# A change to a kernel

A Trainium2 kernel in raw Bass. Each change is traced through the code before it is run; then its result is given, and at the end why.

## The inputs

From the reference program:

~~~python
D_MODEL = 1024
BATCH = 1
SEQ = 512
DEPTH = 1
D_MIX = D_MODEL
D_LRU = D_MIX // 2
LRU_HEADS = 8
LRU_HEAD_DIM = D_LRU // LRU_HEADS
CONV_WIDTH = 4
LRU_C = 8.0
D_FOURIER = D_MIX - D_LRU
FOURIER_GROUPS = 4
FOURIER_GROUP_DIM = D_FOURIER // FOURIER_GROUPS
D_IN_PROJ = 2 * D_LRU + D_FOURIER
N_EXPERTS = 16
CAPACITY_FACTOR = 2
D_FF_EXPERT = 2 * D_MODEL
EPS = 1e-6
CHUNK = 64
LEFT_CHUNKS = 8
BAND_CHUNKS = LEFT_CHUNKS + 1
BAND = BAND_CHUNKS * CHUNK
N_HEADS = 8
HEAD_DIM = 64
ATTN_WIDTH = N_HEADS * HEAD_DIM
MAX_REL = 128
N_REL = CHUNK + MAX_REL
ATTN_SCALE = 1.0 / math.sqrt(HEAD_DIM)
NEG_INF = -1e30
SSM_WIDTH = 512
SSM_GROUP = 16
SSM_GROUPS = SSM_WIDTH // SSM_GROUP
SSM_STATE = 64
DT_MIN = 0.001
DT_MAX = 0.1
NORM_EPS = 1e-6
IN_COLS = 4 * ATTN_WIDTH + 2 * SSM_WIDTH + 2 * D_MODEL
SPLITS = list(np.cumsum([ATTN_WIDTH, ATTN_WIDTH, ATTN_WIDTH, ATTN_WIDTH, SSM_WIDTH, SSM_WIDTH, D_MODEL])[:])
_drawn_inputs = setup_inputs
def setup_inputs(seed=0):
    out = dict(first_inputs(seed))
    for name, value in second_inputs(seed + 1).items():
        if name != "x":
            out[name + "_2"] = value
    return out
def setup_inputs(seed=0):
    import zlib
    import numpy as np
    out = dict(_drawn_inputs(seed))
    spreads = {}
    factors = {'norm1_g': 3.136,
     'conv_b': 2.914,
     'lru_ba_f': 8.0,
     'lru_bx_f': 8.0,
     'lru_ba_b': 8.0,
     'lru_bx_b': 8.0,
     'norm2_g': 3.665,
     'normf_g': 2.712,
     'norm_gain_2': 8.0,
     'rel_bias_2': 8.0,
     'ssm_a_re_2': 64.0,
     'ssm_a_im_2': 64.0,
     'ssm_log_dt_2': 64.0,
     'ssm_b_re_2': 64.0,
     'ssm_b_im_2': 64.0,
     'ssm_c_re_2': 64.0,
     'ssm_c_im_2': 64.0,
     'b_glu_2': 53.947,
     'gate_bias_2': 40.359,
     'final_gain_2': 7.792}
    for name, (base, spread) in spreads.items():
        noise = np.random.default_rng([zlib.crc32(name.encode()), seed]).standard_normal(out[name].shape)
        drawn = base * np.exp(spread * noise) if base else spread * noise
        out[name] = __import__('jax').numpy.asarray(drawn.astype(out[name].dtype))
    for name, factor in factors.items():
        out[name] = (out[name] * factor).astype(out[name].dtype)
    return out
~~~

## The kernel

This version passes the check below. Parts that the changes do not touch are left out, as marked.

~~~python
from contextlib import ExitStack
import numpy as np
import concourse.bass as bass
from concourse import mybir
f32, f32r = mybir.dt.float32, mybir.dt.float32r
ALU = mybir.AluOpType
ACT = mybir.ActivationFunctionType
AX = mybir.AxisListType.X
P = 128
S = 512
D = 1024
TT = S // P
KT = D // P
LRU = D // 2
CT = LRU // P
CONV = 4
CONV_LEFT = CONV // 2
NE = 16
CAP = 2 * S // NE
FF = 2 * D
EPS = 1e-6
GELU_C = 0.7978845608028654
GELU_A = 0.044715
# ... lines 24 to 41 left out
UNIT = 2048
RING = 12
RING2 = 3
B1_UNITS = 12
WIDE = 2 * UNIT
# ... lines 47 to 54 left out
TINY = -float(np.finfo(np.float32).tiny)
# ... lines 56 to 59 left out
MOE_END = B1_UNITS + NE * E_UNITS
COLS = [("g1", KT), ("g2", KT), ("gb2", KT), ("conv_w", CONV * CT), ("conv_b", CT),
# ... lines 62 to 73 left out
class Jobs:
    def __init__(self, bank_full, unit_used):
        self.bank_full, self.unit_used = bank_full, unit_used
        self.uses, self.told, self.of, self.turn = [0] * 8, [0] * 8, {}, 0
    def add(self, name, bank=None, unit=None):
# ... lines 79 to 84 left out
        else:
            end = (self.unit_used, unit + 1)
        self.of[name] = (bank, self.uses[bank], end)
# ... lines 88 to 94 left out
def build(nc, x, cols_d, cst_d, wbd_d, w_in, dft_s, earlier_d, w_out, w_gate, w_up, w_down, gf_d, w_in2, relp,
          bc_d, w_glu, w_ao, w_so, w_out2, gfin_d, out, u_dram, y_dram, x_dram, l_dram):
    with ExitStack() as ctx:
        base = (nc.sbuf_base + 31) // 32 * 32
        ends = {}
        def area(name, off, *shape, parts=P, dtype=f32):
            n = int(np.prod(shape))
            assert off >= 0 and off + n <= SBUF, (name, off + n)
            ends[name] = off + -(-n // 8) * 8
            v = nc.alloc_sbuf_tensor_at(name, [P, n], dtype, offset=base + 4 * off)[0:parts, :]
            if len(shape) == 1:
                return v
            letters = "abcd"[:len(shape)]
            return v.rearrange(f"p ({' '.join(letters)}) -> p {' '.join(letters)}",
                               **dict(zip(letters[1:], shape[1:])))
# ... lines 110 to 115 left out
        wide = [area(f"wide{s}", s * WIDE, WIDE) for s in range(WIDE_RING)]
        xres = area("xres", RING * UNIT, TT, D)
        nrm = area("nrm", ends["xres"], TT, D)
        hT = area("hT", ends["nrm"], KT, S)
        hT_hi = area_r("hT_hi", ends["nrm"], KT, S)
        hT_lo = area_r("hT_lo", ends["xres"], KT, S)
        added, turned_rows = nrm, xres
        hT_lo2 = area_r("hT_lo2", RING * UNIT, KT, S)
        extra = area("extra", ends["xres"], WIDE)
        cols = area("cols", ends["hT"], NCOLS)
        cst = area("cst", ends["cols"], NCST)
        stat = area("stat", ends["cst"], 64)
        hbias = area("hbias", ends["stat"], 3 * KT)
        eps = stat[:, 63:64]
        slot_row = area("slot_row", ends["hbias"], 1, dtype=mybir.dt.uint32)
        Z = ends["slot_row"]
        ident, dft, slotrow = cst[:, 0:P], cst[:, P:3 * P], cst[:, 3 * P:3 * P + CAP]
        group_of = cst[:, 3 * P + CAP:NCST]
# ... lines 134 to 147 stand in the diff
        hi_b1 = [ring_r[9], ring_r[5], ring_r[11], area_r("hi_out", ends["nrm"] + CT * S, UNIT)]
        mix_hi = [hT_hi[:, g, :] for g in range(CT)] + [area_r(f"mix_hi{g}", 3 * UNIT + g * S, S) for g in range(CT)]
        mix_lo = area_r("mix_lo", Z, 2 * CT, S)
        hi_dft = area_r("hi_dft", ends["gt"], NDFT)
        fold = area("fold", ends["hi_dft"], CT, HALF)
        sin_part = area("sin_part", ends["hi_dft"], CT, HB)
        swapped = area("swapped", max(ends["fold"], ends["sin_part"]), S)
        gate_bias = area("gate_bias", ends["swapped"], 4 * CT)
        kpos = area("kpos", ends["gate_bias"], 2 * CT)
        kneg = area("kneg", ends["kpos"], 2 * CT)
        four_hi = area_r("four_hi", 0, 2, 2, CT, P)
        four_lo = area_r("four_lo", ends["four_hi"], 2, 2, CT, P)
        mid_hi = area_r("mid_hi", ends["four_lo"], CT, P)
        mid_lo = area_r("mid_lo", ends["mid_hi"], CT, P)
        aff = area("aff", Z, TT, NE + 2)
        posT = area("posT", ends["aff"], TT, NE + 2)
        sel = area("sel", ends["posT"], TT, CAP)
        gsel = area("gsel", ends["sel"], TT, 2, CAP)
# ... lines 166 to 180 left out
        lent = area("lent", ends["xinT"], WIDE)
        assert ends["lent"] == ends["eo"]
        first_rows = area("first_rows", ends["gsel"], 512)
        early = [area(f"early{EARLY - 1}", ends["nrm"], WIDE)]
        early += [last_early, area("early0", ends["eo"], WIDE)]
# ... lines 186 to 196 left out
        att_a = area("att_a", ends["xres"], 10 * P)
# ... lines 198 to 203 left out
        pT = area("pT", Z, 10 * P)
        gfin = area("gfin", Z, D)
# ... lines 206 to 251 left out
        unit_used = sem("unit_used")
# ... lines 253 to 262 left out
        square_sum, root_mean, normed = sem("square_sum"), sem("root_mean"), sem("normed")
# ... lines 264 to 266 left out
        swap_in, decay_ready, gate_squared = sem("swap_in"), sem("decay_ready"), sem("gate_squared")
        conv_ready, acts_ready, m2_ready, root_ready, lru_done = (
            sem("conv_ready"), sem("acts_ready"), sem("m2_ready"), sem("root_ready"), sem("lru_done"))
        gelu_in, gelu_tanh, gt_free = sem("gelu_in"), sem("gelu_tanh"), sem("gt_free")
        soft_in, soft_out, aff_ready, pos_ready = (
            sem("soft_in"), sem("soft_out"), sem("aff_ready"), sem("pos_ready"))
        earlier_in, sel_ready, gsel_ready, tanh_ready, act_ready = (
            sem("earlier_in"), sem("sel_ready"), sem("gsel_ready"), sem("tanh_ready"), sem("act_ready"))
# ... lines 275 to 295 left out
        jobs = Jobs(bank_full, unit_used)
        for k in range(KT):
            jobs.add(f"xT{k}", k)
        order_b1 = [("in", 0), ("in", 1), ("in", 2), ("in", 3), ("lru", 0), ("in", 4), ("in", 5), ("lru", 1), ("in", 6),
                    ("in", 7), ("lru", 2), ("in", 8)] + [("four", c) for c in range(2)] + [("mid", 0)] + [
            ("in", 9), ("in", 10), ("lru", 3)] + [("mix", g) for g in range(CT)] + [("in", 11)]
# ... lines 302 to 304 left out
        for what, n in order_b1:
# ... lines 306 to 310 left out
            elif what == "lru":
                for i in range(4):
                    jobs.add(f"lru{n}_{i}", unit=W_LRU if (n, i) == (CT - 1, 3) else None)
# ... lines 314 to 318 left out
        for o in range(8):
            jobs.add(f"out{o}", unit=B1_UNITS - 1 if o == 7 else None)
# ... lines 321 to 403 left out
        last_of = {s: B1_UNITS + max(n for n in range(E_UNITS, NE * E_UNITS) if place(n) % MOE_RING == i)
                   for i, s in enumerate(FIRST)}
        loads_b1 = [sum(slot_of(u) == s for u in range(B1_UNITS)) for s in range(RING)]
# ... lines 407 to 415 left out
        split_units = [*in_units[:5], W_DFT, in_units[5], *range(8, B1_UNITS), *range(M, M + 30)]
        split_tiles = [f"{n}{k}" for n, w in (("xT", KT), ("four", 2), ("mix", CT), ("lru", CT), ("yT", KT), ("za", CT), ("y", CT),
# ... lines 418 to 427 left out
        def high_stands(eng, tile):
            eng.wait_ge(hi_ready, split_tiles.index(tile) + 1)
        def both_stand(eng, tile):
            if tile in jobs.of:
                was_read(eng, tile)
            else:
                eng.wait_ge(lo_ready, in_sbuf.index(tile) + 1)
# ... lines 435 to 450 left out
        def _(sp):
            def load(unit, src, inner):
                s = slot_of(unit)
                if unit >= MOE_END:
# ... lines 455 to 457 left out
                    sp.wait_ge(unit_used, last + 1)
                    if v == SLOT8_BACK:
                        sp.wait_ge(*jobs.end(f"pv{PAIRS - 1}"))
                sp.dma_start(view(unit, inner), src).then_inc(ring_full[s], 16)
            for t in range(TT):
                sp.dma_start(xres[:, t, :], x[t * P:(t + 1) * P, :]).then_inc(x_in[t], 16)
            w_in_k = w_in.rearrange("(k p) n -> p k n", p=P)
            top_rows, rest_rows = slice(0, KT // 2), slice(KT // 2, KT)
            sp.dma_start(view(0, 256)[:, top_rows, :], w_in_k[:, top_rows, 0:256]).then_inc(ring_full[0], 16)
            sp.dma_start(view(0, 256)[:, rest_rows, :], w_in_k[:, rest_rows, 0:256]).then_inc(rest_in, 16)
# ... lines 468 to 472 left out
            sp.dma_start(ring[W_DFT][:, 0:NDFT], dft_s).then_inc(ring_full[W_DFT], 16)
            w_out_m = w_out.rearrange("(m p) n -> p m n", p=P)
            load(8, w_out_m[:, 4:6, :], D)
            sp.wait_ge(unit_used, 5)
            load(9, w_out_m[:, 6:8, :], D)
            load(10, w_out_m[:, 0:2, :], D)
            def load_halves(e, m, dst, arrived, i):
# ... lines 480 to 485 left out
                sp.wait_ge(half_used[i], 1)
                sp.dma_start(dst[:, 0:UNIT], src[:, 0:UNIT]).then_inc(half_full[i], 16)
                sp.wait_ge(unit_used, B1_UNITS + i + 1)
                sp.dma_start(dst[:, UNIT:WIDE], src[:, UNIT:WIDE]).then_inc(arrived, 16)
            def load_expert(e, m, dst, arrived, parts=False):
                if m < KT:
                    w, j = (w_gate, w_up)[m % 2], m // 2
                    src = w[bass.ds(e, 1), 2 * j * P:(2 * j + 2) * P, :].rearrange("a (p i) n -> p (a i n)", i=2)
                else:
                    j = m - KT
                    src = w_down[bass.ds(e, 1), 4 * j * P:(4 * j + 4) * P, :].rearrange("a (p i) n -> p (a i n)", i=4)
                    if parts and j == 2:
                        sp.dma_start(dst[:, 0:2 * D], src[:, 0:2 * D]).then_inc(down_rows[2], 16)
                        dst, src = dst[:, 2 * D:], src[:, 2 * D:]
                    elif parts:
                        sp.dma_start(dst[:, 0:2 * D], src[:, 0:2 * D]).then_inc(down_rows[0], 16)
                        sp.dma_start(dst[:, 2 * D:3 * D], src[:, 2 * D:3 * D]).then_inc(down_rows[1], 16)
                        dst, src = dst[:, 3 * D:], src[:, 3 * D:]
                sp.dma_start(dst, src).then_inc(arrived, 16)
            def load_first(n):
                q = place(n)
                load_expert(0, n, moe_ring[q], moe_full[q])
            sp.wait_ge(unit_used, 7)
            load_first(0)
            sp.wait_ge(unit_used, 8)
# ... lines 511 to 518 stand in the diff
            load_first(2)
            sp.wait_ge(unit_used, 10)
            load_first(3)
            load_first(4)
            sp.wait_ge(unit_used, 11)
            load_first(6)
            sp.wait_ge(unit_used, B1_UNITS)
            load_first(7)
            sp.wait_ge(*jobs.end("logitT"))
            load_first(9)
            sp.wait_ge(*jobs.end("logits"))
            load_expert(0, LENT, lent, lent_full)
            load_halves(0, E_UNITS - 1, moe_ring[0], moe_full[0], 0)
            def load_turn(i, first=False, final=False):
                for r in range(TURN):
                    for m in range(E_UNITS):
                        n = (r + 1) * E_UNITS + m
                        q = place(n)
                        if first and q == MOE_RING + 1:
                            load_halves(r + 1, m, moe_ring[1], moe_full[1], 1)
                            continue
                        if first:
                            sp.wait_ge(unit_used, B1_UNITS + before_in_ring[q - MOE_RING] + 1)
                        else:
                            sp.wait_ge(unit_used, i * (TURN * E_UNITS) + (B1_UNITS + n - MOE_RING + 1))
# ... lines 544 to 546 left out
            with sp.Fori(1, NE // TURN - 1) as i:
# ... lines 548 to 551 left out
            for u, c in enumerate(order):
# ... lines 553 to 557 left out
                if u == RING2 - 1:
                    for t in range(TT):
                        sp.wait_ge(between, t + 1)
                        sp.dma_start(x_dram[t * P:(t + 1) * P, :], added[:, t, :]).then_inc(x_saved, 16)
            sp.wait_ge(x_saved, 16 * TT)
            sp.wait_ge(slot_x2_out, 16)
            sp.wait_ge(*jobs.end(f"pv{PAIRS - 1}"))
            sp.dma_start(added, x_dram.rearrange("(t p) n -> p t n", p=P)).then_inc(x_back, 16)
# ... lines 566 to 568 left out
            for i in range(4):
                load(MOE_END + 26 + i, w_out2.rearrange("(m p) n -> p m n", p=P)[:, 2 * i:2 * i + 2, :], D)
            for o in range(2 * TT):
                t, h = o // 2, slice(o % 2 * 512, o % 2 * 512 + 512)
                sp.wait_ge(final_ready, o + 1)
                sp.dma_start(out[t * P:(t + 1) * P, h], added[:, t, h]).then_inc(stored, 16)
            sp.wait_ge(stored, 16 * 2 * TT)
        @block.tensor
        def _(pe):
# ... lines 578 to 602 left out
            def project(name, w, c0, rows, kn, tiles=None):
                if tiles is None:
                    b = start(name)
                for k in range(kn):
                    if tiles is not None:
                        both_stand(pe, f"{tiles}{k}")
# ... lines 609 to 613 left out
            def top_first(unit, names, tiles, low, order):
# ... lines 615 to 617 left out
                for k, ns in [(one, (0,)), (two, (0,)), (one, (1,)), (two, (1,))] + [(k, (0, 1)) for k in order[2:]]:
                    high_stands(pe, f"{tiles}{k}")
# ... lines 620 to 632 left out
                for n, name in enumerate(names):
                    for k in order:
                        both_stand(pe, f"{tiles}{k}")
# ... lines 636 to 638 left out
            def turned(t):
                for h in range(2):
                    b = start(f"xb{t}_{h}")
                    for q in range(4):
                        k = 4 * h + q
                        last = pe.transpose(b[:, q * P:(q + 1) * P], xres[:, t, k * P:(k + 1) * P], ident)
# ... lines 645 to 657 left out
            def out_project(prefix, rows, unit0, ms, rows_ready, router=False):
                for u, m0 in enumerate(ms):
                    unit = unit0 + u
                    for m in range(m0, m0 + 2):
                        both_stand(pe, rows_ready(m))
                    split(unit)
                    w = both(unit, D)
# ... lines 665 to 675 left out
                    if not tail:
                        last.then_inc(unit_used, 1)
            pe.wait_ge(cst_in, 16)
            transposes("xT", 0, nrm)
            for what, n in order_b1:
# ... lines 681 to 688 left out
                elif what == "four":
                    if n == 0:
                        pe.wait_ge(folded, 2)
                    for part in range(2):
                        b = start(f"four{n}_{part}")
                        rows = (fold, mixT[:, CT:2 * CT, 0:HALF])[part]
# ... lines 695 to 698 left out
                elif what == "mid":
                    b = start("mid")
                    for g in range(CT):
                        last = pe.matmul(b[0:1, g * P:(g + 1) * P], mixT[:, CT + g, HALF:HB], dft[:, 0:P],
                                         start=True, stop=True)
                    finish("mid", last)
                elif what == "lru":
# ... lines 706 to 710 left out
                    for d in range(2):
                        one, two = start(f"lru{n}_{2 * d}"), start(f"lru{n}_{2 * d + 1}")
                        for a in range(2):
                            here, there = slice(64 * a, 64 * a + 64), slice(64 - 64 * a, 128 - 64 * a)
                            first = pe.matmul(one[here, :], wbd[here, 8 * d + n, here], conv[here, n, :],
# ... lines 716 to 718 left out
                        finish(f"lru{n}_{2 * d}", first)
                        finish(f"lru{n}_{2 * d + 1}", second)
                else:
                    if n == 0:
                        split(W_DFT)
                        for c in range(2):
                            for part in range(2):
                                both_stand(pe, f"four{c}_{part}")
                        both_stand(pe, "mid")
# ... lines 728 to 739 left out
            out_project("out", lambda m: (mix_hi[m], mix_lo[:, m, :]), 8, (4, 6, 0, 2),
                        lambda m: f"mix{m - CT}" if m >= CT else f"lru{m}", router=True)
# ... lines 742 to 764 left out
            def gather(rows=xres, b=0):
# ... lines 766 to 783 left out
            def expert(e, turn, r, final=False):
# ... lines 785 to 806 left out
                for m in range(KT):
# ... lines 808 to 818 left out
                    last.then_inc(unit_used, 1)
# ... lines 820 to 852 left out
                for j in range(4):
# ... lines 854 to 874 left out
                    last.then_inc(unit_used, 1)
# ... lines 876 to 910 left out
            for part in range(2):
                b = start(f"rows{part}")
                for t in range(TT):
                    for q in range(2):
                        last = pe.matmul(b[CAP * q:CAP * q + CAP, 0:half], sel[:, t, :],
                                         xres[:, t, 512 * q + half * part:512 * q + half * part + half],
# ... lines 917 to 939 left out
            for u in range(2):
# ... lines 941 to 950 left out
                if u == 0:
                    last.then_inc(unit_used, 1)
# ... lines 953 to 1058 left out
        def _(act_e):
            steps = [0]
            def link(ins):
                steps[0] += 1
                ins.then_inc(act_step, 1)
                act_e.wait_ge(act_step, steps[0])
            act_e.dma_start(cst, cst_d).then_inc(cst_in, 16)
            act_e.dma_start(cols, cols_d).then_inc(cols_in, 16)
            def deviations():
                act_e.wait_ge(eps_set, 1)
                act_e.activation(stat[:, 61:62], eps, ACT.Sqrt)
                for t in range(TT):
                    act_e.wait_ge(x_in[t], 16)
                    act_e.activation(nrm[:, t, :], xres[:, t, :], ACT.Square, scale=D ** -0.5,
                                     accum_out=stat[:, t:t + 1]).then_inc(square_sum, 1)
                    act_e.wait_ge(square_sum, t + 1)
                    act_e.activation(stat[:, 4 + t:5 + t], stat[:, t:t + 1], ACT.Sqrt, bias=eps).then_inc(deviation, 1)
            def scaled_hi(prefix, gain, order=range(KT)):
                for k in order:
                    full(act_e, f"{prefix}{k}")
                    tile_hi(hT_hi[:, k, :], bank[k][:, :], scale=col(gain, k))
# ... lines 1080 to 1082 left out
            def weights_hi(unit):
                loaded(act_e, unit)
                if unit == 9:
                    act_e.wait_ge(unit_used, 6)
                elif unit == 10:
                    act_e.wait_ge(unit_used, 8)
                elif unit == 11:
                    act_e.wait_ge(unit_used, 8)
                elif unit in in_units[2:]:
                    act_e.wait_ge(unit_used, in_units[in_units.index(unit) - 2] + 1)
                elif unit in (M, M + 1):
                    s = B2_HI[unit - M]
                    act_e.wait_ge(unit_used, last_of[s // 2] + 1)
                elif unit > M:
                    act_e.wait_ge(unit_used, unit - 1)
# ... lines 1098 to 1107 left out
            link(act_e.activation(kneg, kneg, ACT.Exp, scale=-1.0))
            act_e.activation(kneg, kneg, ACT.Ln, bias=1.0).then_inc(lam_ln, 1)
            act_e.wait_ge(pad_zero, 1)
            def project_out(n):
                copy_out(f"in{n}", lrux[:, n, CONV_LEFT:CONV_LEFT + S] if n < CT else mixT[:, n if n < 8 else n - 8, :])
            def gates(c):
                if c == 0:
                    act_e.wait_ge(k_ready, 1)
                for d in range(2):
                    tile = gt[:, d, :, :]
                    if c:
                        act_e.wait_ge(gt_free, c)
                    for j in range(2):
                        name = f"lru{c}_{2 * d + j}"
                        full(act_e, name)
                        read(name, act_e.activation(tile[:, j, :], bank[jobs.bank(name)][:, :], ACT.Tanh, scale=0.5,
                                                    bias=gate_bias[:, (2 * d + j) * CT + c:(2 * d + j) * CT + c + 1]))
                    was_read(act_e, f"lru{c}_{2 * d}")
                    k = CT * d + c
                    act_e.activation(tile[:, 2, :], tile[:, 0, :], ACT.Exp, scale=kpos[:, k:k + 1],
                                     bias=kpos[:, k:k + 1])
                    act_e.activation(tile[:, 3, :], tile[:, 0, :], ACT.Tanh, scale=kneg[:, k:k + 1],
                                     bias=kneg[:, k:k + 1]).then_inc(decay_ready, 1)
                    act_e.wait_ge(decay_ready, 2 * c + d + 1)
                    act_e.activation(tile[:, 0, :], tile[:, 2, :], ACT.Square).then_inc(acts_ready, 1)
            def roots_of(c):
                for d in range(2):
                    act_e.wait_ge(m2_ready, 2 * c + d + 1)
                    act_e.activation(gt[:, d, 3, :], gt[:, d, 3, :], ACT.Sqrt).then_inc(root_ready, 1)
            def sine_out(g):
                copy_out(f"sin{g}", sin_part[:, g, :], bank[jobs.bank(f"sin{g}")][:, 0:HB])
            def mix_out(g):
                was_read(act_e, f"cos{g}")
                tile_hi(mix_hi[CT + g], mixT[:, CT + g, :])
            def gelu_tanhs(c):
                act_e.wait_ge(gelu_in, c + 1)
                act_e.activation(lrux[:, c, 0:S], lrux[:, c, 0:S], ACT.Tanh, scale=GELU_C * GELU_A).then_inc(gelu_tanh, 1)
            def gate_out(c):
                project_out(8 + c)
                was_read(act_e, f"in{8 + c}")
                act_e.wait_ge(conv_ready, c + 1)
                act_e.activation(lrux[:, c, 0:S], mixT[:, c, :], ACT.Square).then_inc(gate_squared, 1)
            project_out(0)
            project_out(1)
            weights_hi(2)
            project_out(2)
            project_out(3)
            weights_hi(3)
            gates(0)
            roots_of(0)
            project_out(4)
            project_out(5)
            weights_hi(4)
            gates(1)
            project_out(6)
            project_out(7)
            roots_of(1)
            weights_hi(W_DFT)
            weights_hi(7)
            gates(2)
            gate_out(0)
            for c in range(2):
                for part in range(2):
# ... lines 1171 to 1182 left out
            mix_out(0)
            mix_out(1)
            roots_of(3)
            mix_out(2)
            mix_out(3)
            weights_hi(9)
            gate_out(3)
            for c in range(CT):
                gelu_tanhs(c)
            weights_hi(10)
            for c in range(CT):
                act_e.wait_ge(lru_done, c + 1)
                tile_hi(mix_hi[c], mixT[:, c, :])
            weights_hi(11)
            for t in range(TT):
                def turned_out(hs):
                    for h in hs:
                        name = f"xb{t}_{h}"
# ... lines 1201 to 1218 stand in the diff
            copy_out("scoreT", score, bank[jobs.bank("scoreT")][0:NE, :])
            half = CAP * 4
            for part in range(2):
                copy_out(f"rows{part}", first_rows[:, half * part:half * part + half],
                         bank[jobs.bank(f"rows{part}")][:, 0:half])
            full(act_e, "posT")
            read("posT", act_e.activation(posT[:, :, 0:NE], bank[jobs.bank("posT")][:, 0:TT * NE].rearrange("p (t e) -> p t e", t=TT),
                                          ACT.Copy))
            def expert(e, final=False):
                def filled(b, n):
                    act_e.wait_ge(bank_full[b], e * EF[b] + (moe_told[b] + n + 1))
                if final:
                    for t in range(TT):
                        b = SCATTER[2 * t + 1]
                        act_e.wait_ge(bank_read[b], e * EU[b] + moe_uses[b])
                        if t:
                            act_e.wait_ge(x_sums, t)
                        act_e.activation(flat(act), added[:, t, :], ACT.Square, scale=D ** -0.5,
# ... lines 1237 to 1240 left out
                        act_e.activation(flat(actT), turned_rows[:, t, :], ACT.Square, scale=D ** -0.5,
                                         accum_out=stat[:, 32 + t:33 + t]).then_inc(gained_sums, 1)
                act_e.wait_ge(unit_used, e * E_UNITS + (B1_UNITS + KT - 1))
                for b in range(2):
                    act_e.activation(th[:, b, :], bank[1 + b][:, :], ACT.Tanh, scale=0.5).then_inc(tanh_ready, 1)
# ... lines 1246 to 1254 left out
                if not final:
                    act_e.wait_ge(unit_used, e * E_UNITS + (B1_UNITS + E_UNITS))
# ... lines 1257 to 1261 left out
            act_e.activation(flat(xinT), bank[7][:, :], ACT.Square, scale=D ** -0.5,
                             accum_out=stat[:, 44:45]).then_inc(slot_sums, 1)
            loaded(act_e, M)
            act_e.wait_ge(unit_used, last_of[B2_HI[0] // 2] + 1)
            act_e.activation(hi_of(M)[:, 0:UNIT // 2], ring[slot_of(M)][:, 0:UNIT // 2], ACT.Copy)
            act_e.wait_ge(slot_root, 1)
            act_e.activation(slot_hi, th[:, 0, :], ACT.Copy, scale=stat[:, 50:51]).then_inc(slot_high, 1)
# ... lines 1269 to 1275 left out
            act_e.activation(prep[:, 4, :], prep[:, 1, :], ACT.Exp, scale=float(T8)).then_inc(prep_exp, 1)
            act_e.wait_ge(sin_arg, 1)
            act_e.activation(prep[:, 7, :], prep[:, 5, :], ACT.Sin, scale=0.5).then_inc(prep_sin, 1)
# ... lines 1279 to 1299 left out
            for i in range(STEPS):
                weights_hi(M + 9 + i)
                if i % 2 == 0 and i < HEADS:
# ... lines 1303 to 1307 left out
                    for a in range(2):
                        act_e.wait_ge(shares_ready, i + a + 1)
                        for q in range(TT):
                            last = act_e.activation(att_tile(a, q), att_tile(a, q), ACT.Copy, scale=one_over(a)[:, q:q + 1])
                        last.then_inc(prob_ready, 1)
                for n in range(2):
# ... lines 1314 to 1316 left out
                    if g < 2 * CT:
# ... lines 1318 to 1320 left out
                        act_e.activation(dst, src, ACT.Tanh, scale=0.5).then_inc(th_ready, 1)
                    else:
# ... lines 1323 to 1326 left out
                        read(name, act_e.activation(dst, src, ACT.Tanh, scale=0.5, bias=hbias[:, KT + j:KT + 1 + j]))
# ... lines 1328 to 1345 left out
                if i in (GELU_STEP, GELU_STEP + 1):
                    cs = range(2 * (i - GELU_STEP), 2 * (i - GELU_STEP) + 2)
                    for c in cs:
                        act_e.wait_ge(ygelu_in, c + 1)
                        act_e.activation(tmp[:, c % 2, :], tmp[:, c % 2, :], ACT.Tanh, scale=GELU_C).then_inc(ytanh, 1)
# ... lines 1351 to 1355 left out
            for n in range(CT):
# ... lines 1357 to 1360 left out
                read(name, act_e.activation(ysT[:, n, :], bank[jobs.bank(name)][:, :], ACT.Tanh, scale=0.25,
# ... lines 1362 to 1374 left out
            for o in range(2 * TT):
                was_read(act_e, f"fin{o}")
                h = slice(o % 2 * 512, o % 2 * 512 + 512)
                act_e.activation(turned_rows[:, o // 2, h], added[:, o // 2, h], ACT.Square, scale=D ** -0.5,
                                 accum_out=stat[:, 40 + o:41 + o]).then_inc(square_sum, 1)
                if o % 2:
                    t = o // 2
                    act_e.wait_ge(half_sum, t + 1)
                    act_e.wait_ge(square_sum, 2 * TT + o + 1)
# ... lines 1384 to 1386 left out
        def _(pool):
            steps = [0]
            def link(ins):
                steps[0] += 1
                ins.then_inc(pool_step, 1)
                pool.wait_ge(pool_step, steps[0])
            def roots(n0, count0):
                for t in range(TT):
                    pool.wait_ge(square_sum, count0 + t + 1)
                    c = stat[:, n0 + t:n0 + t + 1]
                    link(pool.tensor_scalar(c, c, 1.0 / D, EPS, ALU.mult, ALU.add))
                    pool.tensor_tensor(stat[:, n0 + 4 + t:n0 + 5 + t], c, stat[:, 62:63], ALU.pow).then_inc(root_mean, 1)
            pool.memset(eps, EPS).then_inc(eps_set, 1)
            pool.memset(lrux, 0.0).then_inc(pad_zero, 1)
            link(pool.memset(stat[:, 62:63], -0.5))
            def swap(c):
                pool.wait_ge(conv_ready, c + 1)
                if c:
                    full(pool, f"lru{c - 1}_3")
                for a in range(2):
# ... lines 1407 to 1412 stand in the diff
            for t in range(TT):
                c, g = stat[:, 28 + t:29 + t], stat[:, 36 + t:37 + t]
                pool.wait_ge(x_sums, t + 1)
                link(pool.tensor_scalar(c, stat[:, 24 + t:25 + t], 1.0, EPS, ALU.mult, ALU.add))
                link(pool.tensor_scalar(g, c, EPS, 0.0, ALU.mult, ALU.add))
                pool.wait_ge(gained_sums, t + 1)
                link(pool.tensor_tensor(g, g, stat[:, 32 + t:33 + t], ALU.add))
                pool.tensor_tensor(g, g, stat[:, 62:63], ALU.pow).then_inc(root_mean, 1)
            for t in range(TT):
                c = stat[:, 28 + t:29 + t]
                pool.tensor_tensor(c, c, stat[:, 62:63], ALU.pow).then_inc(x_root, 1)
            pool.wait_ge(bank_full[0], moe_told[0] + LAST * EF[0])
            for n in range(2):
                pool.dma_start(gf_half[64 * n:64 * n + 64, :], gf_d[512 * n:512 * n + 512].partition_broadcast(64)
                               ).then_inc(gf_half_in, 16)
            pool.wait_ge(bank_read[6], jobs.before("yT6"))
            pool.tensor_tensor(stat[:, 50:51], stat[:, 49:50], stat[:, 62:63], ALU.pow).then_inc(slot_root, 1)
            pool.tensor_tensor(stat[:, 51:52], stat[:, 48:49], stat[:, 62:63], ALU.pow).then_inc(slot_root, 1)
# ... lines 1431 to 1494 left out
            for t in range(TT):
                c = stat[:, 48 + t:49 + t]
                pool.wait_ge(square_sum, 2 * TT + 2 * t + 1)
                pool.tensor_scalar(c, stat[:, 40 + 2 * t:41 + 2 * t], 1.0, EPS, ALU.mult, ALU.add).then_inc(half_sum, 1)
        @block.vector
        def _(dve):
            steps = [0]
            def link(ins):
                steps[0] += 1
                ins.then_inc(dve_step, 1)
                dve.wait_ge(dve_step, steps[0])
            def tt(out_, a, b, op):
                return dve.tensor_tensor(out_, a, b, op)
            def stt(out_, a, s, b, op0, op1):
                return dve.scalar_tensor_tensor(out_, a, s, b, op0, op1)
            def normalise(n0, count0, dst, tiles=range(TT)):
                for t in tiles:
                    dve.wait_ge(root_mean, count0 + t + 1)
                    dve.tensor_scalar(dst[:, t, :], xres[:, t, :], stat[:, n0 + 4 + t:n0 + 5 + t], None,
# ... lines 1514 to 1518 left out
            def tile_lo(tile, dst, src, hi):
                high_stands(dve, tile)
                tt(dst, src, hi, ALU.subtract).then_inc(lo_ready, 1)
            def scaled_lo(prefix, gain, ks, low):
                for k in ks:
                    if prefix == "xT" and k >= 3 * KT // 4:
                        full(dve, f"{prefix}{KT - 1}")
                    high_stands(dve, f"{prefix}{k}")
                    read(f"{prefix}{k}", stt(low[:, k, :], bank[k][:, :], col(gain, k), hT_hi[:, k, :], ALU.mult,
                                             ALU.subtract))
            for t in range(TT):
                dve.wait_ge(deviation, t + 1)
                link(dve.reciprocal(stat[:, 4 + t:5 + t], stat[:, 4 + t:5 + t]))
                dve.tensor_scalar(nrm[:, t, :], xres[:, t, :], stat[:, 4 + t:5 + t], None, ALU.mult).then_inc(normed, 1)
# ... lines 1533 to 1551 left out
            def convolved(c):
                was_read(dve, f"in{c}")
                o = conv[:, c, :]
                link(dve.tensor_scalar(o, lrux[:, c, 0:S], col("conv_w", c), col("conv_b", c), ALU.mult, ALU.add))
                for k in range(1, CONV):
                    last = stt(o, lrux[:, c, k:k + S], col("conv_w", k * CT + c), o, ALU.mult, ALU.add)
                    if k < CONV - 1:
                        link(last)
                last.then_inc(conv_ready, 1)
            def recurrence_inputs(c):
                for d in range(2):
                    dve.wait_ge(acts_ready, 2 * c + d + 1)
                    stt(gt[:, d, 3, :], gt[:, d, 0, :], 1.0, gt[:, d, 3, :], ALU.add, ALU.mult).then_inc(m2_ready, 1)
                for d in range(2):
                    last = stt(gt[:, d, 1, :], gt[:, d, 1, :], 1.0, conv[:, c, :], ALU.add, ALU.mult)
                link(last)
            def recurrence_scans(c):
                for d in range(2):
                    dve.wait_ge(root_ready, 2 * c + d + 1)
                    link(stt(gt[:, d, 1, :], gt[:, d, 3, :], 0.5, gt[:, d, 1, :], ALU.mult, ALU.mult))
                    a, b, h = gt[:, d, 2, :], gt[:, d, 1, :], gt[:, d, 0, :]
                    if d:
                        a, b, h = a[:, ::-1], b[:, ::-1], h[:, ::-1]
                    link(dve.tensor_tensor_scan(h, a, b, 0.0, ALU.mult, ALU.add))
                tt(conv[:, c, :], gt[:, 0, 0, :], gt[:, 1, 0, :], ALU.add).then_inc(gt_free, 1)
            def folds():
                for g in range(CT):
                    was_read(dve, f"in{CT + g}")
                f = mixT[:, CT:2 * CT, :]
                dve.tensor_copy(fold[:, :, 0:1], f[:, :, 0:1])
                link(tt(fold[:, :, 1:HALF], f[:, :, 1:HALF], f[:, :, S - 1:HALF:-1], ALU.add))
                dve.memset(f[:, :, 0:1], 0.0).then_inc(folded, 1)
                tt(f[:, :, 1:HALF], f[:, :, 1:HALF], f[:, :, S - 1:HALF:-1], ALU.subtract).then_inc(folded, 1)
            def unfold(g):
                was_read(dve, f"sin{g}")
                full(dve, f"cos{g}")
                y, b = mixT[:, CT + g, :], bank[jobs.bank(f"cos{g}")]
                tt(y[:, 0:HB], b[:, 0:HB], sin_part[:, g, :], ALU.subtract)
                read(f"cos{g}", tt(y[:, S - 1:HALF:-1], b[:, 1:HALF], sin_part[:, g, 1:HALF], ALU.add))
            def mix_low(g):
                tile_lo(f"mix{g}", mix_lo[:, CT + g, :], mixT[:, CT + g, :], mix_hi[CT + g])
            def gated_lru(c):
                dve.wait_ge(gelu_tanh, c + 1)
                link(stt(mixT[:, c, :], lrux[:, c, 0:S], 1.0, mixT[:, c, :], ALU.add, ALU.mult))
                stt(mixT[:, c, :], mixT[:, c, :], 0.5, conv[:, c, :], ALU.mult, ALU.mult).then_inc(lru_done, 1)
            def gelu_cubes():
                for c in range(CT):
                    dve.wait_ge(gate_squared, c + 1)
                    g = lrux[:, c, 0:S]
                    stt(g, g, 1.0 / GELU_A, mixT[:, c, :], ALU.add, ALU.mult).then_inc(gelu_in, 1)
            convolved(0)
            convolved(1)
            weights_lo(2)
            convolved(2)
            weights_lo(3)
            recurrence_inputs(0)
            convolved(3)
            recurrence_scans(0)
            weights_lo(4)
            recurrence_inputs(1)
            folds()
            recurrence_scans(1)
            weights_lo(W_DFT)
            weights_lo(7)
            recurrence_inputs(2)
            for c in range(2):
                for part in range(2):
                    name = f"four{c}_{part}"
                    high_stands(dve, name)
                    read(name, tt(flat(four_lo[:, c, part, :, :]), bank[jobs.bank(name)][:, :],
                                  flat(four_hi[:, c, part, :, :]), ALU.subtract))
            high_stands(dve, "mid")
# ... lines 1624 to 1637 left out
            def lru_low(c):
                tile_lo(f"lru{c}", mix_lo[:, c, :], mixT[:, c, :], mix_hi[c])
# ... lines 1640 to 1643 left out
            lru_low(1)
            gated_lru(3)
            lru_low(2)
            lru_low(3)
            weights_lo(11)
            def residual(prefix, scale, os=range(8)):
                for o in os:
                    name = f"{prefix}{o}"
                    r = xres[:, o // 2, o % 2 * 512:o % 2 * 512 + 512]
                    full(dve, name)
                    read(name, stt(r, bank[jobs.bank(name)][:, :], scale, r, ALU.mult, ALU.add))
            def in_place(t):
                full(dve, f"xb{t}_1")
                normalise(8, 0, xres, range(t, t + 1))
            residual("out", 1.0, range(4))
            in_place(0)
            residual("out", 1.0, range(4, 6))
            in_place(1)
# ... lines 1662 to 1667 stand in the diff
            dve.tensor_copy(aff[:, :, NE:NE + 1], col("place", 0, TT).unsqueeze(2))
            dve.memset(posT[:, :, NE:NE + 2], 0.0)
            in_place(3)
            dve.reciprocal(stat[:, 0:4], stat[:, 12:16])
            full(dve, "logits")
            gates_of, width = aff[:, :, 0:NE], [P, TT, NE]
            read("logits", tt(gates_of, bank[jobs.bank("logits")][:, 0:P].rearrange("p (t e) -> p t e", t=TT)[:, :, 0:NE],
                              stat[:, 12:16].unsqueeze(2).to_broadcast(width), ALU.mult))
            was_read(dve, "logits")
            link(dve.tensor_reduce(stat[:, 16:20], gates_of, AX, ALU.max))
            tt(gates_of, gates_of, stat[:, 16:20].unsqueeze(2).to_broadcast(width), ALU.subtract).then_inc(soft_in, 1)
            dve.memset(ones, 1.0)
            dve.wait_ge(soft_out, 1)
            link(dve.tensor_reduce(stat[:, 20:24], gates_of, AX, ALU.add))
            link(dve.reciprocal(stat[:, 20:24], stat[:, 20:24]))
            tt(aff[:, :, 0:NE], aff[:, :, 0:NE], stat[:, 20:24].unsqueeze(2).to_broadcast([P, TT, NE]),
               ALU.mult).then_inc(aff_ready, 1)
            def select(e):
# ... lines 1686 to 1707 left out
            dve.wait_ge(earlier_in, 16)
            full(dve, "row0")
            for t in range(TT):
                last = dve.scalar_tensor_tensor(counted, bank[jobs.bank("row0")][:, :], aff[:, t, 0:1],
                                                earlier[:, (TT - 1 - t) * P:(TT - 1 - t) * P + S], ALU.subtract, ALU.is_gt,
# ... lines 1713 to 1733 left out
            def slot_products(e, factor=0.5):
                for b in range(2):
                    dve.wait_ge(tanh_ready, 2 * e + (b + 1))
                    stt(th[:, b, :], th[:, b, :], 1.0, bank[1 + b][:, :], ALU.add, ALU.mult).then_inc(bank_read[1 + b], 1)
                dve.wait_ge(unit_used, e * E_UNITS + (B1_UNITS + KT))
                for b in range(2):
                    dve.wait_ge(bank_read[1 + b], e * EU[1 + b] + (moe_uses[1 + b] + 1))
                    stt(act[:, b, :], th[:, b, :], factor, bank[3 + b][:, :], ALU.mult, ALU.mult).then_inc(act_ready, 1)
            def expert(e, plain=False, first=False):
# ... lines 1743 to 1757 left out
                for o, b in enumerate(SCATTER):
# ... lines 1759 to 1761 left out
                    if first:
                        stt(r, xres[:, o // 2, cs], stat[:, o // 2:o // 2 + 1], bank[b][:, :], ALU.mult,
# ... lines 1764 to 1783 left out
            for t in range(TT):
                dve.wait_ge(x_root, t + 1)
                stt(added[:, t, :], added[:, t, :], stat[:, 28 + t:29 + t], gfb, ALU.mult, ALU.mult).then_inc(between, 1)
# ... lines 1787 to 1796 left out
            dve.wait_ge(unit_used, MOE_END)
            tt(th[:, 0, :], bank[7][:, :], gf_half, ALU.mult).then_inc(slot_gained, 1)
            dve.wait_ge(slot_gained, 1)
            dve.scalar_tensor_tensor(th[:, 1, :], th[:, 0, :], 1.0 / D, th[:, 0, :], ALU.mult, ALU.mult,
# ... lines 1801 to 1803 left out
            stt(stat[:, 49:50], stat[:, 48:49], EPS, bank[6][:, 1:2], ALU.mult, ALU.add).then_inc(bank_read[6], 1)
            dve.wait_ge(slot_high, 1)
            dve.wait_ge(slot_gained, 1)
            stt(slot_lo, th[:, 0, :], stat[:, 50:51], slot_hi, ALU.mult, ALU.subtract).then_inc(slot_low, 1)
# ... lines 1808 to 1834 left out
            link(stt(p(8), p(5), -PI_HI, p(2), ALU.mult, ALU.add))
            link(stt(p(8), p(5), -PI_MID, p(8), ALU.mult, ALU.add))
            link(stt(p(5), p(5), -PI_LO, p(8), ALU.mult, ALU.add))
# ... lines 1838 to 1953 left out
            def lag_rows(c):
# ... lines 1955 to 1959 left out
                stt(lagsb[:, T8 - 1, :], diag, col("skip", c), b[:, 0:SG], ALU.mult, ALU.add)
# ... lines 1961 to 1967 left out
            def gelu_end(c):
                dve.wait_ge(ytanh, c + 1)
                stt(yT[:, c, :], tmp[:, c % 2, :], 1.0, yT[:, c, :], ALU.add, ALU.mult).then_inc(y_ready, 1)
                dve.wait_ge(y_ready, c + 1)
            def scores_out(p, a):
                h = 2 * p + a
                for q in range(TT):
# ... lines 1975 to 1982 left out
                    moved = stt(dst[:, nk - near:nk], src[:, nk - near:nk], SCALE,
# ... lines 1984 to 1993 left out
            for i in range(STEPS):
                if i % 2 == 0 and 0 < i <= HEADS:
# ... lines 1996 to 1999 left out
                    read(name, stt(z, bank[jobs.bank(name)][:, :], 0.5, z, ALU.mult, ALU.mult))
# ... lines 2001 to 2011 left out
                for n in range(2):
                    g = 2 * i + n
                    if g < 2 * CT:
# ... lines 2015 to 2017 left out
                        read(name, stt(dst, dst, 1.0, bank[jobs.bank(name)][:, :], ALU.add, ALU.mult))
# ... lines 2019 to 2024 left out
                if i in (GELU_STEP, GELU_STEP + 1):
                    cs = range(2 * (i - GELU_STEP), 2 * (i - GELU_STEP) + 2)
                    for c in cs:
# ... lines 2028 to 2030 left out
                        link(dve.tensor_scalar(s, s, GELU_A, 1.0, ALU.mult, ALU.add))
# ... lines 2032 to 2036 left out
            def attention_out(d):
# ... lines 2038 to 2040 left out
                read(name, stt(gaT[:, d, :], gaT[:, d, :], 1.0, bank[jobs.bank(name)][:, :], ALU.add, ALU.mult))
# ... lines 2042 to 2046 left out
            for c in range(CT):
# ... lines 2048 to 2053 left out
                link(stt(tmp[:, 1, :], ysT[:, c, :], 1.0, tmp[:, 0, :], ALU.add, ALU.mult))
                stt(ysT[:, c, :].rearrange("p (j t) -> p t j", t=T8), tmp[:, 1, :].rearrange("p (t j) -> p t j", t=T8),
# ... lines 2056 to 2063 left out
            for d in range(KT):
# ... lines 2065 to 2069 left out
                read(name, stt(gsT[:, d, :], gsT[:, d, :], 1.0, bank[jobs.bank(name)][:, :], ALU.add, ALU.mult))
# ... lines 2071 to 2079 left out
            def finished(t, hs=(0, 1)):
# ... lines 2081 to 2083 left out
                for h in hs:
                    r = added[:, t, 512 * h:512 * h + 512]
                    stt(r, r, stat[:, 52 + t:53 + t], gfin[:, 512 * h:512 * h + 512], ALU.mult,
                        ALU.mult).then_inc(final_ready, 1)
            def merged_row(o):
                r = added[:, o // 2, o % 2 * 512:o % 2 * 512 + 512]
                full(dve, f"fin{o}")
                read(f"fin{o}", stt(r, bank[jobs.bank(f"fin{o}")][:, :], 0.5, r, ALU.mult, ALU.add))
# ... lines 2092 to 2098 left out
def lay_out(i):
# ... lines 2100 to 2140 left out
    earlier = np.where(np.arange(S + (TT - 1) * P) <= (TT - 1) * P + np.arange(P)[:, None], TINY, 0.0).astype(np.float32)
    return {
        "x": f["x"][0], "cols": cols, "cst": cst, "wbd": bd.reshape(P, -1), "w_in": f["w_in"], "dft_s": dft_s, "earlier": earlier,
# ... lines 2144 to 2149 left out
def kernel(**inputs):
# ... lines 2151 to 2158 left out
    args.append(nc.dram_tensor("out", (S, D), f32, kind="ExternalOutput").ap())
    args.append(nc.dram_tensor("u_scratch", (LRU, T8, NCH), f32, kind="Internal").ap())
    args.append(nc.dram_tensor("y_scratch", (LRU, T8, NCH), f32, kind="Internal").ap())
    args.append(nc.dram_tensor("x_scratch", (S, D), f32, kind="Internal").ap())
# ... lines 2163 to 2165 left out
    return r.results[0]["out"].reshape(1, S, D)
~~~

## The check

Each version is built for the chip and then run in the instruction-level simulator with its race detector on. The run must end, and the outputs must be finite and agree with the reference within bounds. A version can fail by a data race, a semaphore race, a deadlock, NaN or inf, wrong values, a read of memory that it has not written, or a refusal by the build. The simulator fills memory that was never written with NaN and refuses most reads of bytes that still belong to an earlier tile.

## Change 1, to the kernel above

~~~diff
--- before.py
+++ after.py
@@ -134,14 +134,16 @@
         def col(name, i=0, n=1):
             return cols[:, COL[name] + i:COL[name] + i + n]
         mixT = area("mixT", Z, 2 * CT, S)
-        lrux = area("lrux", ends["mixT"], CT, S + CONV)
-        conv = area("conv", ends["lrux"], CT, S)
-        gt = area("gt", ends["conv"], 2, 4, S)
+        conv = area("conv", ends["mixT"], CT, S)
+        lrux = area("lrux", ends["conv"], CT, S + CONV)
+        gt = area("gt", ends["lrux"], 2, 4, S)
+        turned_both = area("turned_both", ends["mixT"], KT, S)
         xT = [area("xT_a", ends["mixT"], KT // 2, S), area("xT_b", ends["mixT"] + KT // 2 * S, KT // 2, S)]
         ring.append(area("ring12", ends["xT_b"], UNIT))
         ring_r.append(area_r("ring12_r", ends["xT_b"], UNIT))
         last_early = area("early1", ends["ring12"], WIDE)
-        squares = area("squares", ends["early1"], D)
+        last_squares = area("last_squares", Z + 2 * WIDE // 4, KT, P)
+        squares = [turned_both[:, :, (TT - 1) * P:]] * (TT - 1) + [last_squares]
         earlier = area("earlier", ends["early1"], S + (TT - 1) * P)
         top = area("top", ends["earlier"], 8, parts=NE)
         gfb = area("gfb", ends["early1"], D)
@@ -511,8 +513,6 @@
             load_first(1)
             load_expert(0, EXTRA, extra, extra_full)
             sp.wait_ge(gt_free, CT)
-            high_stands(sp, f"lru{CT - 1}")
-            both_stand(sp, f"lru{CT - 1}")
             load(11, w_out_m[:, 2:4, :], D)
             load_first(8)
             sp.wait_ge(unit_used, 9)
@@ -1201,18 +1201,17 @@
                         copy_out(name, xT[h][:, :, t * P:(t + 1) * P],
                                  bank[jobs.bank(name)][:, :].rearrange("p (k c) -> p k c", c=P))
                 was_read(act_e, f"out{2 * t + 1}")
+                if t:
+                    act_e.wait_ge(square_sum, TT + t)
                 if t == TT - 1:
                     turned_out((0,))
-                if t:
-                    act_e.wait_ge(square_sum, TT + t)
+                    act_e.wait_ge(unit_used, B1_UNITS)
                 else:
                     act_e.wait_ge(lru_done, CT)
-                act_e.activation(squares, xres[:, t, :], ACT.Square,
+                act_e.activation(squares[t], xres[:, t, :].rearrange("p (k c) -> p k c", c=P), ACT.Square,
                                  accum_out=stat[:, 8 + t:9 + t]).then_inc(square_sum, 1)
                 if t < TT - 1:
                     turned_out((0, 1))
-            act_e.wait_ge(square_sum, 2 * TT)
-            act_e.dma_start(earlier, earlier_d).then_inc(earlier_in, 16)
             copy_out("logitT", logT, bank[jobs.bank("logitT")][:, 0:P])
             act_e.wait_ge(soft_in, 1)
             act_e.activation(aff[:, :, 0:NE], aff[:, :, 0:NE], ACT.Exp).then_inc(soft_out, 1)
@@ -1407,6 +1406,8 @@
                     pool.dma_start(swapped[64 - 64 * a:128 - 64 * a, :], conv[64 * a:64 * a + 64, c, :]).then_inc(swap_in, 16)
             for c in range(CT):
                 swap(c)
+            pool.wait_ge(lru_done, CT)
+            pool.dma_start(earlier, earlier_d).then_inc(earlier_in, 16)
             roots(8, TT)
             pool.wait_ge(unit_used, B1_UNITS + WIDE_RING + EARLY)
             pool.dma_start(gfb, gf_d.partition_broadcast(P)).then_inc(gf_in, 16)
@@ -1662,6 +1663,7 @@
             residual("out", 1.0, range(6, 8))
             name = f"xb{TT - 1}_1"
             full(dve, name)
+            dve.wait_ge(square_sum, 2 * TT - 1)
             read(name, dve.tensor_copy(xT[1][:, :, (TT - 1) * P:TT * P],
                                        bank[jobs.bank(name)][:, :].rearrange("p (k c) -> p k c", c=P)))
             in_place(2)
~~~

### Trace

1. Hunks in order.
 - Layout: `conv` and `lrux` swap places after `mixT`. `turned_both` is a new view from `ends["mixT"]`. `squares` becomes a list: three entries are the last 128 columns of `turned_both`, the fourth is `last_squares` at `Z + 2 * WIDE // 4`.
 - sync queue: the two waits on `lru3` before `load(11, ...)` go; `sp.wait_ge(gt_free, CT)` stays.
 - ScalarE: the `square_sum` wait moves before `turned_out((0,))`; the last turn waits `unit_used` at `B1_UNITS`; the squares have new outputs; the `earlier` DMA and its wait leave.
 - GpSimd: waits `lru_done` at CT and issues the `earlier` DMA.
 - VectorE: waits `square_sum` at `2 * TT - 1` before copying `xb3_1`.

2. Layout in fp32 elements from Z. `mixT` is 8×512: 0..4096. `conv` is 4×512: 4096..6144. `lrux` is 4×516 = 2064: 6144..8208. `gt` is still 8208..12304, so everything chained after `gt` keeps its place. `xT_a` is 4096..6144, `xT_b` 6144..8192, and `ring12`/`ring12_r` 8192..10240. Formerly `lrux` was 4096..6160 and `conv` 6160..8208. The total does not grow.

3. `turned_both` is 8×512 from 4096 to 8192, exactly `xT_a` followed by `xT_b`. `squares[0..2]` is `[:, :, 384:]`, shape [128, 8, 128], which agrees with the input rearranged to `p k c` with c=128. An fp32 ScalarE output in SBUF is legal.

4. Question: does the first square overwrite live `conv` or `lrux`? Turn 0 waits `lru_done` at CT. That count comes from the second instruction of `gated_lru`, the last printed use of `lrux[:, c]` and `conv[:, c]`. Closed by `act_e.wait_ge(lru_done, CT)`.

5. Question: do scratch squares collide with turned rows in the last columns? With TT=4, turn t produces `square_sum` = 4+t+1. Turn 1 waits 5, turn 2 waits 6, turn 3 waits 7. Turns 0 to 2 copy columns `t*P`, which stop before 384. Turn 3's `turned_out((0,))` now follows the wait for 7, so the turn 2 square has finished before `xT[0]` columns 384.. are written. VectorE writes the same columns of `xT[1]` after `dve.wait_ge(square_sum, 2 * TT - 1)`, which is 7. VectorE's residuals 6 and 7 come before that wait, and the turn 2 square needs only `out5`, so no cycle forms.

6. `last_squares` spans Z+2048..3072, inside `mix_lo`/`mixT`. The PE reads `mix_lo` in the out projection, and turn 3 waits `unit_used` at 12, after all eight out tiles. The printed early writes there (`aff` 0..72, `posT` 72..144) are below it. Areas on the omitted lines 166 to 180 cannot be checked.

7. Question: does the earlier issue of `earlier` damage anything? It writes 14336..15232, inside the old `squares`, whose first write was also guarded by `lru_done` CT. The region may hold the end of `sin_part`, `swapped` and the gate constants. `gate_out(3)` runs after `mix_out(3)`, whose `was_read` of `cos3` covers the unfolds, and `gated_lru(3)` follows it through `gelu_cubes`. The last gates feed the last scan, which also precedes `lru_done` 4. GpSimd later runs `roots(8, TT)`, which needs `square_sum` 5, and that has `lru_done` CT as its own condition; no cycle. The reader waits `earlier_in` 16.

8. Now the removed waits. `high_stands` and `both_stand` on `lru3` meant that `tile_lo` for `lru3` was done, hence `gated_lru(3)` was done. What remains before `load(11)` is `unit_used` at 8 (before `load_first(1)`) and `gt_free` at CT. `slot_of` is not printed, so where does unit 11 land? Three printed facts point to `ring12`: `ring.append` adds a thirteenth slot, it lies at 8192 over `gt`, and the load waits for `gt_free`. The old waits on `lru3` fit too, since old `conv` ended at 8208, sixteen elements into `ring12`.

9. Question: does the new order remove that overhang? `lrux` now ends at 8208, also sixteen elements into `ring12`. Row 3 starts at 6144 + 3×516 = 7692, so the overlap is `lrux[:, 3, 500:516]`. Are those only pad columns? No: `lrux[:, 3, 0:S]` covers 500..511. `gate_out(3)` writes its Square there, `gelu_cubes` updates it, `gelu_tanhs(3)` applies Tanh there, and `gated_lru(3)` reads it.

10. Are these ordered before the load? `gt_free` is incremented by `tt(conv[:, c, :], ...)` at the end of `recurrence_scans(c)`; count 4 says only that the last scan is done. `gated_lru(3)` multiplies by `conv[:, 3, :]`, so it comes after. `unit_used` at 8 counts six input units, `W_LRU` and `W_DFT`: it says `in11`'s matmuls ended, while ScalarE must still evacuate `in11` and square it. No increment from `gelu_in`, `gelu_tanh` or `lru_done` is awaited on the sync queue there.

11. `load(11)` writes two rows of D, 2048 elements from the start of the slot, so elements 0..15 of `ring12` are written while ScalarE and VectorE still write and read `lrux[:, 3, 500:512]`. DMA and engines are separate agents with only semaphores between them. This also works the other way: the Square or Tanh can spoil sixteen columns of the `w_out` weights. The omitted wait inside `load` is on `unit_used` for an earlier user of the slot, which does not cover these accesses.

12. Forecast: the scratch squares, the moved `earlier` DMA and the VectorE copy all close. The load of unit 11 against `lrux` row 3 does not, given unit 11 in `ring12`, the one point resting on an unprinted mapping. The race detector should report that unordered pair before any value comparison; wrong values come second.

Verdict before the run: it fails with a data race (chance of passing: 8 in 100).

### Result

The version failed with a data race.

~~~text
RaceCondition: Single-core race (core 0)
WRITE(ring12_98) without proper synchronization with prior op WRITE(lrux_93) which is DVE instruction #112, but this WRITE is only synchronized with DVE instructions through #108. The current op is SDMA packets on HWDGE queue of SP (qSPDynamicHW) engines 0,1,2,3,4,5,6,7,8,9,10,11,12,13,14,15 (#19 on engine 0).
Prior Instruction I-6340 : DVE TensorScalarPtr wait:S[gate_squared]>=4 out=[dt.float32@lrux_93_set+1548:[[2064, 128], [1, 512]]] in=[dt.float32@lrux_93_set+1548:[[2064, 128], [1, 512]], 22.363860002236386, dt.float32@mixT_91_set+1536:[[4096, 128], [1, 512]]] op0=AluOpType.add reverse0=False op1=AluOpType.mult reverse1=False apply_transpose=False is_tensor_scalar_addr=False is_scalar_tensor_tensor=True is_tensor_tensor_scan=False negate_second_output=False  update:S[gelu_in]++1
Current Instruction I-216 :  SP DMACopy wait:S[gt_free]>=4 out=[dt.float32@ring12_98_set:[[2048, 128], [1024, 2], [1, 1024]]] in=[dt.float32@in_w_out_set+262144:[[1024, 128], [131072, 2], [1, 1024]]] queue=qSPDynamicHW mode=Copy oob_is_err=True cce_op=AluOpType.bypass single_packet=False ant_dge_precooked=True  update:S[ring_full12]+=16
~~~

## Trying a fix

Steps 8 to 10 found this fault. Unit 11's load (I-216) writes `ring12` after `gt_free` at 4, ordered only behind DVE #108. The cube of `gelu_cubes` (I-6340, DVE #112) writes `lrux` elements 1548 to 2059, the last twelve beyond `ring12`'s start. The gelu needs rows without pads.

~~~diff
--- before.py
+++ after.py
@@ -137,4 +137,5 @@
         conv = area("conv", ends["mixT"], CT, S)
         lrux = area("lrux", ends["conv"], CT, S + CONV)
+        gate_rows = area("gate_rows", ends["conv"], CT, S)
         gt = area("gt", ends["lrux"], 2, 4, S)
         turned_both = area("turned_both", ends["mixT"], KT, S)
@@ -515,4 +516,6 @@
             sp.wait_ge(gt_free, CT)
             load(11, w_out_m[:, 2:4, :], D)
+            high_stands(sp, f"lru{CT - 1}")
+            both_stand(sp, f"lru{CT - 1}")
             load_first(8)
             sp.wait_ge(unit_used, 9)
@@ -1142,10 +1145,10 @@
             def gelu_tanhs(c):
                 act_e.wait_ge(gelu_in, c + 1)
-                act_e.activation(lrux[:, c, 0:S], lrux[:, c, 0:S], ACT.Tanh, scale=GELU_C * GELU_A).then_inc(gelu_tanh, 1)
+                act_e.activation(gate_rows[:, c, :], gate_rows[:, c, :], ACT.Tanh, scale=GELU_C * GELU_A).then_inc(gelu_tanh, 1)
             def gate_out(c):
                 project_out(8 + c)
                 was_read(act_e, f"in{8 + c}")
                 act_e.wait_ge(conv_ready, c + 1)
-                act_e.activation(lrux[:, c, 0:S], mixT[:, c, :], ACT.Square).then_inc(gate_squared, 1)
+                act_e.activation(gate_rows[:, c, :], mixT[:, c, :], ACT.Square).then_inc(gate_squared, 1)
             project_out(0)
             project_out(1)
@@ -1594,10 +1597,10 @@
             def gated_lru(c):
                 dve.wait_ge(gelu_tanh, c + 1)
-                link(stt(mixT[:, c, :], lrux[:, c, 0:S], 1.0, mixT[:, c, :], ALU.add, ALU.mult))
+                link(stt(mixT[:, c, :], gate_rows[:, c, :], 1.0, mixT[:, c, :], ALU.add, ALU.mult))
                 stt(mixT[:, c, :], mixT[:, c, :], 0.5, conv[:, c, :], ALU.mult, ALU.mult).then_inc(lru_done, 1)
             def gelu_cubes():
                 for c in range(CT):
                     dve.wait_ge(gate_squared, c + 1)
-                    g = lrux[:, c, 0:S]
+                    g = gate_rows[:, c, :]
                     stt(g, g, 1.0 / GELU_A, mixT[:, c, :], ALU.add, ALU.mult).then_inc(gelu_in, 1)
             convolved(0)
~~~

`gate_rows` is 4×512 from 6144 to 8192 and ends where `ring12` starts. Its row c overlaps only `lrux` rows c-1 and c, whose convolutions are behind `conv_ready` at c+1. The padded `lrux` is last read by `convolved(3)`, before `gt_free` at 4. Unit 11 still loads early; the two waits now protect `load_first(8)`, likely aimed at `early1` over `sin_part`. The total is unchanged. The main risk is an unprinted area under `last_squares`. Chance of passing: 80 in 100.

The patched version failed with a data race.

~~~text
RaceCondition: Single-core race (core 0)
WRITE(logT_135) without proper synchronization with prior op WRITE(last_squares_102) which is Activation instruction #128, but this WRITE is only synchronized with Activation instructions through #127.
Prior Instruction I-5275 : ACT Activation wait:S[unit_used]>=12 out=[dt.float32@last_squares_102_set:[[1024, 128], [1, 1024]], dt.float32@stat_88_set+11:[[64, 128], [1, 1]]] in=[dt.float32@xres_79_set+3072:[[4096, 128], [1, 1024]], 0, 1, 0] func=ActivationFunctionType.Square  update:S[square_sum]++1
Current Instruction I-5277 : ACT Activation wait:S[bank_full1]>=7 out=[dt.float32@logT_135_set:[[128, 128], [1, 128]]] in=[dt.float32@bank1_set:[[512, 128], [1, 128]], 0, 1, 0] func=ActivationFunctionType.Copy  update:S[bank_read1]++1
~~~

### A second try, on top of the first

The run shows the first fault gone: the message no longer names `ring12` or `lrux`, and another fault that it hid now shows. Activation #128 (I-5275), waiting `unit_used` at 12, is the square of turn 3: it writes 1024 elements of `last_squares` from Z+2048 and increments `square_sum`, to 8. The next write, I-5277, is `copy_out("logitT", logT, ...)`. It waits only `bank_full1` at 7 and is ordered behind Activation #127. The reported race means that `logT`, allocated on an unprinted line, shares bytes with `last_squares`; issue order on ScalarE is no completion. Change 1 set this off by removing `act_e.wait_ge(square_sum, 2 * TT)` along with the `earlier` DMA. The DMA can stay on GpSimd, but the wait has to stand before the copy. Moving either area would rest on unprinted offsets.

~~~diff
--- before.py
+++ after.py
@@ -1216,4 +1216,5 @@
                 if t < TT - 1:
                     turned_out((0, 1))
+            act_e.wait_ge(square_sum, 2 * TT)
             copy_out("logitT", logT, bank[jobs.bank("logitT")][:, 0:P])
             act_e.wait_ge(soft_in, 1)
~~~

Four deviation squares and four of these turns make 8, so the wait returns exactly when the last square is complete, and `logT` is written after it. All eight increments come from earlier ScalarE instructions whose conditions do not need `logT`, so no deadlock forms. VectorE's softmax writes follow the square through `root_mean`. What remains is a writer in an unprinted line that reaches `last_squares` sooner, or a third hidden fault. Chance of passing: 85 in 100.

The patched version passed the check.

The run confirms both repairs together; the patched version was not run on a chip. `gate_rows` and the wait before `logT` cure the two races. The two `lru3` waits before `load_first(8)` rest on a guess at left-out lines, and no run shows a need for them: every later load on the sync queue stands behind them, which gives up part of the change. "The gelu needs rows without pads": a wait on `lru_done` would also serve.

## Why change 1 failed

The rule: a DMA write needs a semaphore path from each earlier access of the same bytes by another engine, and `gt_free`, raised by the last scan's final add, comes before the gelu work on VectorE. Before the change `conv` had the overhang, and the two `lru3` waits protected it.

The second fault has the same rule within one engine: a later ScalarE write of shared bytes needs a wait that covers the earlier one, or an explicit drain. Before the change the scratch stood at `ends["early1"]`, and the removed wait also stood before the copy to `logT`.

A chip would be exposed to the first race too: the Trainium skill's overview, "Trainium Architecture — The Big Picture", says that engines synchronise only through semaphores and that unsynced access to the same memory is a real hazard. Gate values or `w_out` weights could be spoiled; not run.

The trace in hindsight. Steps 9 and 10 decided the first fault. Step 8 inferred the slot because `slot_of` is left out; the message settles it, naming `ring12` and the `w_out` source offset 262144, row 256.

Step 11, "spoil sixteen columns": the Square and Tanh cover `0:S`, so twelve elements, 500..511. The same step's "omitted wait inside `load`" is in fact printed: `sp.wait_ge(unit_used, last + 1)` stands below `if unit >= MOE_END:`, with lines 455 to 457 left out between them, and unit 11 is below `MOE_END`; the message shows I-216 with the wait on `gt_free` alone. Step 5, "needs only `out5`": the turn 2 square also stands behind `act_e.wait_ge(square_sum, TT + t)`, for 6; the finding of no cycle stands.

Step 6 left areas on unseen lines open, and the first try's run found one there: `logT` shares bytes with `last_squares`. Step 12's "the scratch squares [...] all close" was therefore too strong. Step 1 had noted that the wait leaves with the `earlier` DMA, but no step asked what else that wait ordered. The patched version keeps `last_squares` at Z+2048. Step 7's account of what the `earlier` region held rests partly on left-out lines.

To carry over. When adjacent buffers swap places and waits on one are dropped, recompute which buffer's tail now overlaps a DMA target, and check that the remaining semaphore comes after that buffer's last use, not the old neighbour's. When a scratch area moves, keep the wait for its last write until every later access of its new bytes has been checked, those on the same engine included.
